# A change to a kernel

A Trainium2 kernel in Tile. Each change is traced through the code before it is run; then its result is given, and at the end why.

## The inputs

From the reference program:

~~~python
D_MODEL = 1024
BATCH = 1
SEQ = 512
DEPTH = 2
N_MIXERS = 2
N_A = (DEPTH + 1) // 2
N_B = DEPTH // 2
HG_HEAD_DIM = 128
HG_HEADS = D_MODEL // HG_HEAD_DIM
HG_DIM = HG_HEADS * HG_HEAD_DIM
HG_CHUNK = 64
D_INNER = 2 * D_MODEL
SSM_HEAD_DIM = 64
SSM_HEADS = D_INNER // SSM_HEAD_DIM
SSM_GROUPS = 8
SSM_HPG = SSM_HEADS // SSM_GROUPS
SSM_STATE = 128
SSM_CONV = 5
SSD_CHUNK = 128
GN = SSM_GROUPS * SSM_STATE
CONV_DIM = D_INNER + 2 * GN
B_PROJ = 2 * D_INNER + 2 * GN + 2 * SSM_HEADS
D_FF = ((8 * D_MODEL // 3 + 255) // 256) * 256
FFN_CONV = 3
EPS = 1e-6
kernel_name = "hgrn2_mamba2_convglu_bidir_hybrid"
_first_inputs = setup_inputs
_narrow_inputs = setup_inputs
~~~

The reference program's inputs, by name, type and shape:

~~~text
x: float32 [1, 512, 1024]
norm1_w: float32 [2, 1024]
norm2_w: float32 [2, 1024]
a_w_in: float32 [1, 1024, 5120]
a_lb_logits: float32 [3, 1024]
a_norm_w: float32 [1, 128]
a_w_out: float32 [1, 1024, 1024]
b_w_in: float32 [1, 1024, 6208]
b_conv_w: float32 [1, 5, 4096]
b_conv_b: float32 [1, 4096]
b_dt_bias: float32 [1, 2, 32]
b_a_log: float32 [1, 2, 32]
b_d_skip: float32 [1, 32]
b_norm_w: float32 [1, 2048]
b_w_out: float32 [1, 2048, 1024]
ffn_w_in: float32 [2, 1024, 5632]
ffn_conv_w: float32 [2, 3, 2816]
ffn_conv_b: float32 [2, 2816]
ffn_w_out: float32 [2, 2816, 1024]
final_norm_w: float32 [1024]
~~~

## The kernel

This version passes the check below.

~~~python
from collections import deque
from contextlib import ExitStack
import concourse.bass as bass
import concourse.tile as tile
from concourse import mybir
from concourse._compat import with_exitstack
from concourse.masks import make_identity
F32 = mybir.dt.float32
F32R = mybir.dt.float32r
I32 = mybir.dt.int32
U8 = mybir.dt.uint8
AF = mybir.ActivationFunctionType
ALU = mybir.AluOpType
PSUM = bass.MemoryType.PSUM
DRAM = bass.MemoryType.DRAM
P = 128
Q = 32
T = 512
NB = T // P
D = 1024
ND = D // P
EPS = 1e-6
HGH = 8
DI = 2048
NG = 8
NH = 32
DFF = 2816
NFF = DFF // P
FHALF = (12, 10)
HEADS = ((66, 136), (90, 170), (133, 209), (169, 250), (213, 292), (248, 315), (293, 353), (314, 368))
HSTEPS = (1, 1, 2, 3, 4, 5, 6, 7, 8.3, 9.5, 10, 11, 12)
MAMBA = [(c[0], int(c[1:])) for c in "p0 z0 p1 z1 p2 z2 o1 p3 o1 z3 o2 p4 z4 o2 p5 z5 o2 p6 z6 p7 z7 o8".split()]
STEPS = (33, 44, 45, 50, 53, 57, 61, 66, 71, 77, 78, 81, 89)
LATE = {0: 18, 3: 2, 5: 3, 6: 3}
DTCOL = 64
SZ = 3
ARTANH = (0.11619523831039165, 0.1085165786592581, 0.14296291676788242, 0.19999850679099573, 0.33333333668798704)
def fl(t):
    return t.rearrange("p a b -> p (a b)")
def view(ap, offset, dims):
    return bass.AP(tensor=ap.tensor, offset=ap.offset + offset, ap=[ap.ap[0], *dims])
@with_exitstack
def tile_trunk(ctx: ExitStack, tc: tile.TileContext, x, norm1_w, norm2_w, a_w_in, a_lb_logits, a_norm_w, a_w_out,
               b_w_in, b_conv_w, b_conv_b, b_dt_bias, b_a_log, b_d_skip, b_norm_w, b_w_out,
               ffn_w_in, ffn_conv_w, ffn_conv_b, ffn_w_out, final_norm_w, out):
    nc = tc.nc
    V, A, G, PE = nc.vector, nc.scalar, nc.gpsimd, nc.tensor
    cst = ctx.enter_context(tc.tile_pool(name="cst", bufs=1))
    wp = ctx.enter_context(tc.tile_pool(name="wp", bufs=2))
    ps = ctx.enter_context(tc.tile_pool(name="ps", bufs=3, space=PSUM))
    dram = ctx.enter_context(tc.tile_pool(name="dram", bufs=1, space=DRAM))
    def proj_ps():
        return ps.tile([P, T], F32, tag="pp", name="pp", bufs=3)
    def misc_ps():
        return ps.tile([P, T], F32, tag="pm", name="pm", bufs=5)
    ident = cst.tile([P, P], F32, name="ident")
    make_identity(nc, ident)
    ones = cst.tile([P, P], F32, name="ones")
    V.memset(ones, 1.0)
    nhalf = cst.tile([P, NB], F32, name="nhalf")
    A.activation(nhalf, ones[:, 0:NB], AF.Copy, scale=-0.5)
    h = [cst.tile([P, T], F32, name=f"h{d}") for d in range(ND)]
    uhi = [cst.tile([P, T], F32R, name=f"uhi{d}") for d in range(ND)]
    ulo = [cst.tile([P, T], F32R, name=f"ulo{d}") for d in range(ND)]
    rbc = cst.tile([P, T], F32, name="rbc")
    ssum = cst.tile([P, T], F32, name="ssum")
    rtok = cst.tile([P, NB], F32, name="rtok")
    masks = {}
    colp = cst.tile([P, 4, P], F32, name="colp")
    coln = cst.tile([P, 16], F32, name="coln")
    dtbias = cst.tile([P, 1], F32, name="dtbias")
    nega = cst.tile([P, 1], F32, name="nega")
    lb = cst.tile([P, 8], F32, name="lb")
    olb = cst.tile([P, 8], F32, name="olb")
    W_N1 = (4, 0)
    def col(w, i):
        return (coln if w[0] == 4 else colp[:, w[0], :])[:, w[1] + i:w[1] + i + 1]
    def pv(p):
        return p.rearrange("p (a b) -> p a b", b=P)
    def bmask(m):
        return m.unsqueeze(1).to_broadcast([P, NB, m.shape[1]])
    plan, ready = deque(), deque()
    def want(key, parts, nk):
        for k0 in range(0, nk, 4):
            plan.append((key, [x[k0 * P:min(nk, k0 + 4) * P] for x in parts]))
    def want_out(key, w_out, k0, nk):
        for c in range(4):
            want((key, c), [w_out[k0 * P:(k0 + nk) * P, c * 256:(c + 1) * 256]], nk)
    def load(parts):
        nk = parts[0].shape[0] // P
        raw = wp.tile([P, 4, 256], F32, tag="raw", name="raw", bufs=3)
        c0 = 0
        for src in parts:
            n = src.shape[1]
            nc.sync.dma_start(raw[:, :nk, c0:c0 + n], src.rearrange("(k p) c -> p k c", p=P))
            c0 += n
        return raw, nk, c0
    def halves(raw, nk, c0):
        hi = wp.tile([P, 4, 256], F32R, tag="whi", name="whi", bufs=4)
        lo = wp.tile([P, 4, 256], F32R, tag="wlo", name="wlo", bufs=4)
        r = raw[:, :nk, :c0]
        A.copy(hi[:, :nk, :c0], r)
        V.tensor_tensor(lo[:, :nk, :c0], r, hi[:, :nk, :c0].bitcast(F32), ALU.subtract)
        return hi, lo
    def fetch(n):
        while plan and len(ready) < n:
            k, parts = plan.popleft()
            ready.append((k, halves(*load(parts))))
    def take(key, ahead=2):
        got = []
        while (ready or plan) and (ready[0][0] if ready else plan[0][0]) == key:
            if not ready:
                k, parts = plan.popleft()
                ready.append((k, halves(*load(parts))))
            got.append(ready.popleft()[1])
        assert got, key
        fetch(ahead)
        def part(i, k, c0, n=P):
            return got[k // 4][i][:, k % 4, c0:c0 + n]
        return part
    def mm3(dst, lhi, llo, rhi, rlo, start, stop):
        PE.matmul(dst, lhi, rhi, start=start, stop=False)
        PE.matmul(dst, lhi, rlo, start=False, stop=False)
        PE.matmul(dst, llo, rhi, start=False, stop=stop)
    def proj_ch(p, w, c0):
        yield from proj_chs([(p, w, c0)])
    def proj_chs(ps):
        for k in range(ND):
            for p, w, c0 in ps:
                mm3(p, w(0, k, c0), w(1, k, c0), uhi[k], ulo[k], k == 0, k == ND - 1)
            if k % 2:
                yield 2 * len(ps)
    def proj_tok(p, w, blks):
        for i, b in enumerate(blks):
            bs = slice(b * P, b * P + P)
            for k in range(ND):
                mm3(p[:, i * 256:(i + 1) * 256], uhi[k][:, bs], ulo[k][:, bs], w(0, k, 0, 256), w(1, k, 0, 256),
                    k == 0, k == ND - 1)
                if k % 4 == 3:
                    yield 2
    def weave(fill, jobs, t=0):
        todo = sorted(((t, i) for i, (_, times) in enumerate(jobs) for t in times), reverse=True)
        for c in fill:
            t += c
            while todo and todo[-1][0] <= t:
                next(jobs[todo.pop()[1]][0], None)
        while todo:
            next(jobs[todo.pop()[1]][0], None)
    def run(g):
        for _ in g:
            pass
    def prep(d, w, tmp):
        split(d, w, h[d])
        squares(d, tmp)
    def split(d, w, src):
        A.activation(uhi[d], src, AF.Copy, scale=col(w, d))
        V.scalar_tensor_tensor(ulo[d], src, col(w, d), uhi[d].bitcast(F32), ALU.mult, ALU.subtract)
    def squares(d, tmp, ts=slice(0, T), add=True):
        if d == 0:
            A.activation(ssum[:, ts], h[d][:, ts], AF.Square)
        else:
            sq = tmp.tile([P, T], F32, tag="pr", name="sq", bufs=2)
            A.activation(sq[:, ts], h[d][:, ts], AF.Square)
            if not add:
                return sq
            V.tensor_tensor(ssum[:, ts], ssum[:, ts], sq[:, ts], ALU.add)
    def stats(tmp, blocks=range(NB), more=()):
        pst = misc_ps()
        for b in blocks:
            for n, s in enumerate((ssum, *more)):
                for j in range(0, P, Q):
                    PE.matmul(pst[j:j + Q, b:b + 1], s[:, b * P + j:b * P + j + Q], ones[:, 0:1],
                              start=n == 0, stop=n == len(more))
        bs = slice(blocks[0], blocks[-1] + 1)
        ms = tmp.tile([P, NB], F32, tag="ms", name="ms", bufs=2)
        V.tensor_scalar(ms[:, bs], pst[:, bs], 1.0 / D, EPS, ALU.mult, ALU.add)
        G.tensor_tensor(rtok[:, bs], ms[:, bs], nhalf[:, bs], ALU.pow)
    def spread(tmp):
        dg = tmp.tile([P, T], F32, tag="pr", name="dg", bufs=2)
        for b in range(NB):
            V.tensor_scalar(dg[:, b * P:(b + 1) * P], ident, rtok[:, b:b + 1], None, ALU.mult)
        pb = misc_ps()
        PE.matmul(pb, ones, dg, start=True, stop=True)
        A.copy(rbc, pb)
    def out_proj(key, yhi, ylo, after):
        nk = len(yhi)
        for c in range(4):
            w = take((key, c))
            for i in range(2):
                d = 2 * c + i
                p = proj_ps()
                for k in range(nk):
                    mm3(p, w(0, k, i * P), w(1, k, i * P), yhi[k], ylo[k], k == 0, k == nk - 1)
                    if k % 2:
                        yield 2
                V.tensor_tensor(h[d], h[d], p, ALU.add)
                if after is not None:
                    after(d)
    w_in = a_w_in[0]
    for j in range(HGH // 2):
        for i in range(5):
            want(("a", j, i), [w_in[:, 1024 * i + 256 * j:1024 * i + 256 * (j + 1)]], ND)
    want_out("ao0", a_w_out[0], 0, 6)
    want_out("ao1", a_w_out[0], 6, 2)
    def want_ffn(l):
        w_in, f = ffn_w_in[l], 0
        for n in FHALF:
            for f0 in range(f, f + n, 2):
                want((l, "g", f0), [w_in[:, f0 * P:f0 * P + 256]], ND)
                want((l, "v", f0), [w_in[:, DFF + f0 * P:DFF + f0 * P + 256]], ND)
            want_out((l, f), ffn_w_out[l], f, n)
            f += n
    want_ffn(0)
    w_in = b_w_in[0]
    nout = 0
    for step in MAMBA:
        g = step[1]
        if step[0] == "p":
            want(("bc", g), [w_in[:, 4096 + P * g:4096 + P * (g + 1)], w_in[:, 5120 + P * g:5120 + P * (g + 1)]], ND)
            if g == 0:
                want("dt", [w_in[:, 6144:6208]] * 2, ND)
            want(("x", g), [w_in[:, 2048 + 256 * g:2048 + 256 * (g + 1)]], ND)
        elif step[0] == "z":
            want(("z", g), [w_in[:, 256 * g:256 * (g + 1)]], ND)
        else:
            for n in range(g):
                k, c = min(nout // 4 * 2, 6), nout % 4
                k1 = min(k + 2, 7)
                want((("bo", k), c), [b_w_out[0][2 * k * P:2 * k1 * P, c * 256:(c + 1) * 256]], 2 * (k1 - k))
                nout += 1
    assert nout == 16
    want_out(("bo", 7), b_w_out[0], 14, 2)
    want_ffn(1)
    xp_ctx = ExitStack()
    ip = xp_ctx.enter_context(tc.tile_pool(name="inp", bufs=1, reuse_waits="tile"))
    xt = ip.tile([P, 4, NB, 256], F32, name="xt")
    rows = ip.tile([P, 4, P], F32, name="rows")
    n1 = ip.tile([16, P], F32, name="n1")
    nc.scalar.dma_start(n1, norm1_w.rearrange("l (d p) -> (l d) p", p=P))
    def load_x(c):
        nc.sync.dma_start(xt[:, c], x[0, :, c * 256:(c + 1) * 256].rearrange("(b p) f -> p b f", p=P))
    def rowload(g, r, src):
        n = src.shape[0]
        nc.sync.dma_start(rows[r:r + n, g, :], src)
        return (g, r)
    load_x(0)
    parts = [plan.popleft()[1] for _ in range(4)]
    raws = [None] * 4
    raws[0] = load(parts[0])
    load_x(1)
    raws[2] = load(parts[2])
    load_x(2)
    load_x(3)
    raws[1] = load(parts[1])
    W_LB = rowload(0, 24, a_lb_logits.rearrange("l (d p) -> (l d) p", p=P))
    W_N2 = rowload(0, 0, norm2_w.rearrange("l (d p) -> (l d) p", p=P))
    W_FN = rowload(0, 16, final_norm_w.rearrange("(d p) -> d p", p=P))
    W_AN = rowload(0, 48, a_norm_w)
    W_BN = rowload(0, 49, b_norm_w.rearrange("l (d p) -> (l d) p", p=P))
    W_CB = rowload(0, 65, b_conv_b.rearrange("l (d p) -> (l d) p", p=P))
    cw = b_conv_w[0].rearrange("k (d p) -> (k d) p", p=P)
    rowload(1, 0, cw[0:P])
    rowload(2, 0, cw[P:160])
    fw = ffn_conv_w.rearrange("l k (d p) -> l (k d) p", p=P)
    W_FW = [rowload(2, 32, fw[0]), rowload(3, 0, fw[1])]
    W_FB = rowload(3, 66, ffn_conv_b.rearrange("l (d p) -> (l d) p", p=P))
    for r in (0, 64):
        nc.sync.dma_start(dtbias[r:r + 64], b_dt_bias[0].rearrange("a (b c) -> (a b) c", c=1))
        nc.sync.dma_start(nega[r:r + 64], b_a_log[0].rearrange("a (b c) -> (a b) c", c=1))
    raws[3] = load(parts[3])
    def convcol(tap, i):
        return colp[:, 1 + tap // 4, (tap % 4) * 32 + i:(tap % 4) * 32 + i + 1]
    def first_masks():
        si = ip.tile([P, P], I32, name="si")
        ti = ip.tile([P, P], I32, name="ti")
        G.iota(si, pattern=[[0, P]], base=0, channel_multiplier=1)
        G.iota(ti, pattern=[[1, P]], base=0, channel_multiplier=0)
        xf = ip.tile([P, Q], F32, name="xf")
        ge = ip.tile([P, Q], F32, name="ge")
        V.tensor_tensor(mU, si, ti, ALU.is_le)
        si, ti = si[:, 0:Q], ti[:, 0:Q]
        V.tensor_tensor(si, si, ti, ALU.bitwise_xor)
        V.tensor_scalar(si, si, Q - 1, None, ALU.bitwise_and)
        V.tensor_copy(xf, si)
        masks[0] = cst.tile([P, Q], U8, name="m0")
        V.tensor_scalar(masks[0], xf, 0.0, None, ALU.is_equal)
        for m in (2, 4, 8, 16):
            masks[m] = cst.tile([P, Q], U8, name=f"m{m}")
            V.tensor_scalar(ge, xf, float(m), None, ALU.is_ge)
            V.scalar_tensor_tensor(masks[m], xf, float(2 * m), ge, ALU.is_lt, ALU.mult)
    def params():
        for g, n in enumerate((97, 128, 98, 110)):
            pt = misc_ps()
            PE.transpose(pt[:, :n], rows[:n, g, :], ident[:n, :n])
            V.tensor_copy(colp[:, g, :n], pt[:, :n])
        l0, l1, l2 = (colp[:, 0, W_LB[1] + 8 * i:W_LB[1] + 8 * i + 8] for i in range(3))
        lmx = ip.tile([P, 8], F32, name="lmx")
        lex = ip.tile([P, 3, 8], F32, name="lex")
        lsm = ip.tile([P, 8], F32, name="lsm")
        V.tensor_tensor(lmx, l0, l1, ALU.max)
        V.tensor_tensor(lmx, lmx, l2, ALU.max)
        for i, l in enumerate((l0, l1, l2)):
            V.tensor_tensor(lex[:, i, :], l, lmx, ALU.subtract)
        yield
        A.activation(fl(lex), fl(lex), AF.Exp)
        A.activation(nega, nega, AF.Exp)
        V.tensor_scalar(nega, nega, -1.0, None, ALU.mult)
        V.tensor_tensor(lsm, lex[:, 0, :], lex[:, 1, :], ALU.add)
        V.tensor_tensor(lsm, lsm, lex[:, 2, :], ALU.add)
        V.reciprocal(lsm, lsm)
        V.tensor_tensor(lb, lex[:, 0, :], lsm, ALU.mult)
        V.tensor_scalar(olb, lb, -1.0, 1.0, ALU.mult, ALU.add)
    px = {}
    def come(*ds):
        for d in ds:
            px[d] = misc_ps()
            for b in range(NB):
                PE.transpose(px[d][:, b * P:(b + 1) * P], xt[:, d // 2, b, (d % 2) * P:(d % 2 + 1) * P], ident)
    def stay(*ds):
        for d in ds:
            V.tensor_copy(h[d], px[d])
    first = [proj_ps(), proj_ps(), proj_ps(), misc_ps()]
    def first_products(t, k0, nk, w):
        for k in range(k0, k0 + nk):
            for i in range(2):
                ws = slice(i * P, (i + 1) * P)
                mm3(first[2 * t + i], w[0][:, k % 4, ws], w[1][:, k % 4, ws], uhi[k], ulo[k], k == 0, k == ND - 1)
    mU = cst.tile([P, P], U8, name="mU")
    with tc.manual_schedule(engines={mybir.EngineType.PE, mybir.EngineType.DVE, mybir.EngineType.Activation}):
        pt = misc_ps()
        for _ in range(16):
            PE.transpose(pt[:, P:2 * P], ident, ident)
        first_masks()
        PE.transpose(pt[:, :16], n1, ident[:16, :16])
        V.tensor_copy(coln, pt[:, :16])
        come(0, 1, 2, 3)
        split(0, W_N1, px[0])
        split(1, W_N1, px[1])
        w = halves(*raws[0])
        first_products(0, 0, 2, w)
        stay(0, 1)
        come(4, 5)
        split(2, W_N1, px[2])
        split(3, W_N1, px[3])
        first_products(0, 2, 2, w)
        stay(2, 3)
        come(6, 7)
        w = halves(*raws[2])
        split(4, W_N1, px[4])
        split(5, W_N1, px[5])
        first_products(1, 0, 4, w)
        stay(4, 5)
        w = halves(*raws[1])
        split(6, W_N1, px[6])
        split(7, W_N1, px[7])
        first_products(0, 4, 4, w)
        stay(6, 7)
        w = halves(*raws[3])
        fetch(2)
        sq = ip.tile([P, 4, 256], F32, name="sq")
        sqs = ip.tile([P, NB], F32, name="sqs")
        for b in range(NB):
            A.activation(sq, xt[:, :, b, :], AF.Square, accum_out=sqs[:, b:b + 1])
        lower = params()
        next(lower)
        first_products(1, 4, 2, w)
        ms = ip.tile([P, NB], F32, name="ms")
        V.tensor_scalar(ms, sqs, 1.0 / D, EPS, ALU.mult, ALU.add)
        G.tensor_tensor(rtok, ms, nhalf, ALU.pow)
        spread(ip)
        run(lower)
        first_products(1, 6, 2, w)
        fetch(4)
    xp_ctx.close()
    def hgrn2():
        st = ExitStack()
        pool = st.enter_context(tc.tile_pool(name="hg", bufs=1, reuse_waits="tile"))
        yhi = [pool.tile([P, T], F32R, name=f"yhi{i}") for i in range(HGH)]
        ylo = [pool.tile([P, T], F32R, name=f"ylo{i}") for i in range(HGH)]
        def t2k(tag, bufs, name=None):
            return pool.tile([P, T], F32, tag=tag, name=name or tag, bufs=bufs)
        heads = {}
        def proj_pair(j):
            q, F = [], []
            if j > 0:
                wq = take(("a", j, 0))
            for i in range(2):
                if j == 0:
                    p = first[i]
                else:
                    p = proj_ps()
                    yield from proj_ch(p, wq, i * P)
                t = t2k("pr", 2)
                V.tensor_tensor(t, p, rbc, ALU.mult)
                s = t2k("sg_", 1)
                A.activation(s, t, AF.Sigmoid)
                q.append(t2k("q", 3))
                V.tensor_tensor(q[i], t, s, ALU.mult)
                F.append(pool.tile([P, 2, T], F32, tag="F", name="F", bufs=2))
            def gate(i, dr, w, p=None):
                if p is None:
                    p = proj_ps()
                    yield from proj_ch(p, w, i * P)
                t = t2k("pr", 2)
                V.tensor_tensor(t, p, rbc, ALU.mult)
                A.activation(t, t, AF.Sigmoid)
                hd = 2 * j + i
                V.tensor_scalar(F[i][:, dr, :], t, olb[:, hd:hd + 1], lb[:, hd:hd + 1], ALU.mult, ALU.add)
            wf = take(("a", j, 1)) if j > 0 else None
            for i in range(2):
                yield from gate(i, 0, wf, first[2 + i] if j == 0 else None)
            wb = take(("a", j, 2))
            for i in range(2):
                yield from gate(i, 1, wb)
            g = []
            v = pool.tile([P, NB, 256], F32, tag="v", name="v", bufs=2)
            for i in range(2):
                heads[2 * j + i] = (q[i], F[i], v, g)
            wv = take(("a", j, 3))
            for c in range(2):
                p = proj_ps()
                yield from proj_tok(p, wv, (2 * c, 2 * c + 1))
                for b in range(2):
                    A.activation(v[:, 2 * c + b, :], p[:, b * 256:(b + 1) * 256], AF.Copy,
                                 scale=rtok[:, 2 * c + b:2 * c + b + 1])
            wg = take(("a", j, 4))
            for i in range(2):
                p = proj_ps()
                yield from proj_ch(p, wg, i * P)
                t = t2k("pr", 2)
                V.tensor_tensor(t, p, rbc, ALU.mult)
                s = t2k("sg_", 1)
                A.activation(s, t, AF.Sigmoid)
                g.append(t2k("g", 3))
                V.tensor_tensor(g[i], t, s, ALU.mult)
        def mix(hd):
            q, F, v, g = heads[hd]
            i = hd % 2
            KF, QB, QF, KB = range(4)
            kq = pool.tile([P, 4, T], F32, tag="kq", name="kq", bufs=2)
            A.activation(kq[:, KF, :], F[:, 0, :], AF.Copy, scale=-1.0, bias=1.0)
            A.activation(kq[:, KB, :], F[:, 1, :], AF.Copy, scale=-1.0, bias=1.0)
            V.tensor_tensor(kq[:, QF, :], q, F[:, 0, :], ALU.mult)
            V.tensor_tensor(kq[:, QB, :], q, F[:, 1, :], ALU.mult)
            at0 = t2k("at0", 2)
            atd = pool.tile([P, NB, Q], F32, tag="atd", name="atd", bufs=2)
            def strips(lhs, rhs, p):
                for b in range(NB):
                    for j in range(0, P, Q):
                        PE.matmul(p[j:j + Q, b * Q:(b + 1) * Q], lhs(b * P + j), rhs(b * P + j), start=True, stop=True)
            def pq(p):
                return p[:, 0:P].rearrange("p (a b) -> p a b", b=Q)
            ks = t2k("km", 2)
            V.tensor_tensor(ks, kq[:, KF, :], kq[:, KB, :], ALU.add)
            p0 = misc_ps()
            strips(lambda o: ks[:, o:o + Q], lambda o: q[:, o:o + Q], p0)
            yield
            tot = F
            m = 1
            while m < P:
                n2 = T // (2 * m)
                pl = misc_ps()
                if m < Q:
                    km = t2k("km", 2)
                    A.copy(km.rearrange("p (a b c) -> p a b c", b=2, c=m),
                           view(kq, 0, [[2 * m, n2], [3 * T + m, 2], [1, m]]))
                    strips(lambda o: km[:, o:o + Q],
                           lambda o: view(kq, T + o, [[2 * m, Q // (2 * m)], [T + m, 2], [1, m]]), pl)
                    if m == 1:
                        A.copy(atd, pq(pl))
                        V.copy_predicated(atd, bmask(masks[0]), pq(p0))
                    else:
                        V.copy_predicated(atd, bmask(masks[m]), pq(pl))
                elif m == Q:
                    half = ((0, KF, QF, Q), (Q, KB, QB, 0), (2 * Q, KF, QF, 3 * Q), (3 * Q, KB, QB, 2 * Q))
                    for b in range(NB):
                        for j, k, r, t in half:
                            PE.matmul(pl[j:j + Q, b * Q:(b + 1) * Q], kq[:, k, b * P + j:b * P + j + Q],
                                      kq[:, r, b * P + t:b * P + t + Q], start=True, stop=True)
                    for j, k, r, t in half:
                        A.copy(pv(at0[j:j + Q])[:, :, t:t + Q], pq(pl)[j:j + Q])
                    for j in range(0, P, Q):
                        V.tensor_copy(pv(at0[j:j + Q])[:, :, j:j + Q], atd[j:j + Q])
                else:
                    for b in range(NB):
                        PE.matmul(pl[0:64, b * P + 64:b * P + 128], kq[:, KF, b * P:b * P + 64],
                                  kq[:, QF, b * P + 64:b * P + 128], start=True, stop=True)
                        PE.matmul(pl[64:128, b * P:b * P + 64], kq[:, KB, b * P + 64:b * P + 128],
                                  kq[:, QB, b * P:b * P + 64], start=True, stop=True)
                    A.copy(pv(at0[0:64])[:, :, 64:128], pv(pl[0:64])[:, :, 64:128])
                    A.copy(pv(at0[64:128])[:, :, 0:64], pv(pl[64:128])[:, :, 0:64])
                w = T // m
                def tv(half):
                    return view(tot, half, [[w, 2], [2, n2], [0, m]])
                qk2 = view(kq, QF * T + m, [[T, 2], [2 * m, n2], [1, m]])
                kq1 = view(kq, 0, [[T, 2], [2 * m, n2], [1, m]])
                V.tensor_tensor(qk2, qk2, tv(0), ALU.mult)
                V.tensor_tensor(kq1, kq1, tv(1), ALU.mult)
                nt = pool.tile([P, 2, n2], F32, tag=f"tot{m}", name=f"tot{m}", bufs=2 if m > 2 else 1)
                V.tensor_tensor(nt, view(tot, 0, [[w, 2], [2, n2]]), view(tot, 1, [[w, 2], [2, n2]]), ALU.mult)
                tot = nt
                m *= 2
                yield
            kt, blocks = [], ((0, 1, 2), (3, 2, 1))
            for a, bl in zip((KF, KB), blocks):
                pl = misc_ps()
                for n, b in enumerate(bl):
                    PE.transpose(pl[:, n * P:(n + 1) * P], kq[:, a, b * P:(b + 1) * P], ident)
                kt.append(pool.tile([P, 3 * P], F32, tag="kt", name="kt", bufs=2))
                A.copy(kt[-1], pl[:, 0:3 * P])
            yield
            states = {}
            for dr, bl in enumerate(blocks):
                pl = misc_ps()
                for n, b in enumerate(bl):
                    PE.matmul(pl[:, n * P:(n + 1) * P], kt[dr][:, n * P:(n + 1) * P], v[:, b, i * P:(i + 1) * P],
                              start=True, stop=True)
                sd = pool.tile([P, 3, P], F32, tag="sd", name="sd", bufs=2)
                A.copy(sd[:, 0, :], pl[:, 0:P])
                for n in (1, 2):
                    V.scalar_tensor_tensor(sd[:, n, :], sd[:, n - 1, :], tot[:, dr, bl[n]:bl[n] + 1],
                                           pl[:, n * P:(n + 1) * P], ALU.mult, ALU.add)
                for n, b in enumerate(bl):
                    states[dr, b + 1 - 2 * dr] = sd[:, n, :]
            yield
            yield
            po = misc_ps()
            for t in range(NB):
                ts = slice(t * P, (t + 1) * P)
                parts = [(at0[:, ts], v[:, t, i * P:(i + 1) * P])]
                parts += [(kq[:, a, ts], states[dr, t]) for dr, a in ((0, QF), (1, QB)) if (dr, t) in states]
                for n, (l, r) in enumerate(parts):
                    PE.matmul(po[:, ts], l, r, start=n == 0, stop=n == len(parts) - 1)
            on = t2k("on", 1)
            ss = pool.tile([P, NB], F32, tag="ss", name="ss", bufs=2)
            for t in range(NB):
                A.activation(on[:, t * P:(t + 1) * P], po[:, t * P:(t + 1) * P], AF.Square, accum_out=ss[:, t:t + 1])
            V.tensor_scalar(ss, ss, 1.0 / P, EPS, ALU.mult, ALU.add)
            rs = pool.tile([P, NB], F32, tag="rs", name="rs", bufs=2)
            G.tensor_tensor(rs, ss, nhalf, ALU.pow)
            for t in range(NB):
                A.activation(on[:, t * P:(t + 1) * P], po[:, t * P:(t + 1) * P], AF.Copy, scale=rs[:, t:t + 1])
            yield
            pt = misc_ps()
            for t in range(NB):
                PE.transpose(pt[:, t * P:(t + 1) * P], on[:, t * P:(t + 1) * P], ident)
            y = t2k("y", 1)
            V.scalar_tensor_tensor(y, pt, col(W_AN, 0), g[i], ALU.mult, ALU.mult)
            A.copy(yhi[hd], y)
            V.tensor_tensor(ylo[hd], y, yhi[hd].bitcast(F32), ALU.subtract)
            yield
        def fill():
            for j in range(HGH // 2):
                yield from proj_pair(j)
            yield from out_proj("ao0", yhi[:6], ylo[:6], None)
        jobs = [(mix(i), [a + (b - a) * f / 13 for f in HSTEPS]) for i, (a, b) in enumerate(HEADS)]
        with tc.manual_schedule(engines={mybir.EngineType.PE}):
            weave(fill(), jobs, 32)
        run(out_proj("ao1", yhi[6:], ylo[6:], lambda d: prep(d, (W_N2[0], W_N2[1]), pool)))
        stats(pool)
        spread(pool)
        st.close()
    def ffn(l, last, fin):
        st = ExitStack()
        pool = st.enter_context(tc.tile_pool(name="ffn", bufs=1, reuse_waits="tile"))
        gp = [pool.tile([P, T + 2], F32, name=f"gp{i}") for i in range(2)]
        for g in gp:
            V.memset(g[:, 0:1], 0.0)
            V.memset(g[:, T + 1:T + 2], 0.0)
        def gate(f, p):
            g = gp[f % 2]
            V.tensor_tensor(g[:, 1:T + 1], p, rbc, ALU.mult)
            c = pool.tile([P, T], F32, tag="c", name="c", bufs=2)
            A.activation(c, g[:, 0:T], AF.Identity, scale=col(W_FW[l], f), bias=col(W_FB, l * NFF + f))
            for k in (1, 2):
                V.scalar_tensor_tensor(c, g[:, k:k + T], col(W_FW[l], k * NFF + f), c, ALU.mult, ALU.add)
            s = pool.tile([P, T], F32, tag="s", name="s", bufs=3)
            A.activation(s, c, AF.Silu)
            V.tensor_tensor(s, s, rbc, ALU.mult)
            return s
        def val(s, p):
            V.tensor_tensor(s, s, p, ALU.mult)
            yh = pool.tile([P, T], F32R, tag="yh", name="yh", bufs=13)
            yl = pool.tile([P, T], F32R, tag="yl", name="yl", bufs=13)
            A.copy(yh, s)
            V.tensor_tensor(yl, s, yh.bitcast(F32), ALU.subtract)
            return yh, yl
        def proj(w, i):
            p = proj_ps()
            run(proj_ch(p, w, i * P))
            return p
        f = 0
        for n, out_fn in zip(FHALF, (lambda key, yh, yl, pool: run(out_proj(key, yh, yl, None)), last)):
            ys = []
            f0 = f
            while f < f0 + n:
                wg = take((l, "g", f))
                if f == 0:
                    wv = take((l, "v", f))
                    pg, pv = [proj_ps(), proj_ps()], [misc_ps(), misc_ps()]
                    run(proj_chs([(p, w, i * P) for pair, w in ((pg, wg), (pv, wv)) for i, p in enumerate(pair)]))
                    gs = [gate(f + i, pg[i]) for i in range(2)]
                else:
                    gs = [gate(f + i, proj(wg, i)) for i in range(2)]
                    wv = take((l, "v", f))
                    pv = [None, None]
                for i in range(2):
                    ys.append(val(gs[i], proj(wv, i) if pv[i] is None else pv[i]))
                f += 2
            out_fn((l, f0), [y[0] for y in ys], [y[1] for y in ys], pool)
        if fin is not None:
            fin(pool)
        st.close()
    def mamba():
        st = ExitStack()
        pool = st.enter_context(tc.tile_pool(name="mb", bufs=1, reuse_waits="tile"))
        NR = 2 * NH
        H = T // 2
        def t2k(tag, bufs):
            return pool.tile([P, T], F32, tag=tag, name=tag, bufs=bufs)
        col_t = pool.tile([P, NB, NR], F32, name="col_t")
        ec_t = pool.tile([P, NB, NR], F32, name="ec_t")
        dec_t = pool.tile([P, NB, NR], F32, name="dec_t")
        dt_t = pool.tile([P, NB, NR], F32, name="dt_t")
        al_b = pool.tile([P, NR, NB], F32, name="al_b")
        dsk = pool.tile([P, NH], F32, name="dsk")
        ac_d = dram.tile([NR, T], F32, name="ac_d")
        al_d = dram.tile([NR, NB], F32, name="al_d")
        nc.gpsimd.dma_start(dsk, b_d_skip.to_broadcast([P, NH]))
        xp = [pool.tile([P, T + 4], F32, name=f"xp{i}") for i in range(2)]
        for t in xp:
            V.memset(t[:, 0:2], 0.0)
            V.memset(t[:, T + 2:T + 4], 0.0)
        def conv(p, i, ch, tag, bufs):
            t = xp[i % 2]
            V.tensor_tensor(t[:, 2:T + 2], p, rbc, ALU.mult)
            c = t2k(tag, bufs)
            A.activation(c, t[:, 0:T], AF.Identity, scale=convcol(0, ch), bias=col(W_CB, ch))
            for k in range(1, 5):
                V.scalar_tensor_tensor(c, t[:, k:k + T], convcol(k, ch), c, ALU.mult, ALU.add)
            A.activation(c, c, AF.Silu)
            return c
        def r128(tag, bufs=2):
            return t2k(tag, bufs)[:, 0:H]
        def steps(x1):
            bias, na = dtbias, nega
            e, s, s2, acc = r128("sz", SZ), r128("th", 1), r128("pr"), r128("E1")
            V.tensor_scalar(x1, x1, bias, None, ALU.add)
            A.activation(e, x1, AF.Abs)
            A.activation(e, e, AF.Exp, scale=-1.0)
            V.tensor_scalar(s, e, 2.0, None, ALU.add)
            V.reciprocal(s, s)
            V.tensor_tensor(s, s, e, ALU.mult)
            V.tensor_tensor(s2, s, s, ALU.mult)
            V.tensor_scalar(acc, s2, ARTANH[0], None, ALU.mult)
            for k in ARTANH[1:]:
                V.scalar_tensor_tensor(acc, acc, k, s2, ALU.add, ALU.mult)
            V.scalar_tensor_tensor(s, acc, 1.0, s, ALU.add, ALU.mult)
            V.tensor_scalar(x1, x1, 0.0, None, ALU.max)
            dt = r128("E0")
            V.scalar_tensor_tensor(dt, s, 2.0, x1, ALU.mult, ALU.add)
            la, cu = r128("R", 4), r128("R", 4)
            V.tensor_scalar(la, dt, na, None, ALU.mult)
            V.tensor_scalar(e, dt, 1e-38, None, ALU.max)
            A.activation(e, e, AF.Ln)
            al = pool.tile([P, 2], F32, name="al")
            for r0 in range(0, P, NR):
                fw, bw = slice(r0, r0 + NH), slice(r0 + NH, r0 + NR)
                for b in range(2):
                    bs = slice(b * P, (b + 1) * P)
                    V.tensor_tensor_scan(cu[fw, bs], ones[fw], la[fw, bs], 0.0, ALU.mult, ALU.add)
                    rev = [[-1, P]]
                    V.tensor_tensor_scan(view(cu[bw], b * P + P - 1, rev), ones[bw], view(la[bw], b * P + P - 1, rev),
                                         0.0, ALU.mult, ALU.add)
                V.tensor_copy(al[fw], view(cu[fw], P - 1, [[P, 2]]))
                V.tensor_copy(al[bw], view(cu[bw], 0, [[P, 2]]))
            for i in range(2):
                nc.sync.dma_start(ac_d[:, i * H:(i + 1) * H], cu[i * NR:(i + 1) * NR])
                nc.sync.dma_start(al_d[:, 2 * i:2 * i + 2], al[i * NR:(i + 1) * NR])
            nc.sync.dma_start(al_b, al_d.rearrange("(o a) b -> o a b", o=1).to_broadcast([P, NR, NB]))
            V.tensor_tensor(e, e, cu, ALU.subtract)
            yield
            for src, dst, fn in ((cu, ec_t, AF.Exp), (e, col_t, AF.Copy), (dt, dt_t, AF.Copy)):
                pt = misc_ps()
                for b in range(2):
                    PE.transpose(pt[:, b * P:(b + 1) * P], src[:, b * P:(b + 1) * P], ident)
                A.activation(dst.rearrange("p (i b) r -> p b i r", b=2),
                             pt[:, 0:T // 2].rearrange("p (b i r) -> p b i r", b=2, r=NR), fn)
            V.tensor_tensor(dec_t, col_t, al_b.rearrange("p r b -> p b r"), ALU.add)
            A.activation(fl(dec_t), fl(dec_t), AF.Exp)
            A.activation(fl(al_b), fl(al_b), AF.Exp)
        groups = {}
        def proj_group(g):
            wbc = take(("bc", g))
            r = []
            pd = None
            for i, (tag, bufs, ch) in enumerate((("sb", 1, 16 + g), ("sc", 2, 24 + g))):
                p = proj_ps()
                if g == 0 and i == 0:
                    pd = proj_ps()
                    wd = take("dt")
                    yield from proj_chs([(p, wbc, 0), (pd, wd, 0)])
                else:
                    yield from proj_ch(p, wbc, i * P)
                r.append(conv(p, i, ch, tag, bufs))
                if pd is not None and i == 0:
                    x1 = r128("cb", 1)
                    for n in range(2):
                        rs = slice(n * NR, (n + 1) * NR)
                        hs = slice(n * H, (n + 1) * H)
                        V.tensor_tensor(x1[rs], pd[rs, hs], rbc[rs, hs], ALU.mult)
            wx = take(("x", g))
            for i in range(2):
                p = proj_ps()
                yield from proj_ch(p, wx, i * P)
                r.append(conv(p, i, 2 * g + i, "sx", 2))
                if g == 0 and i == 0:
                    step0 = steps(x1)
                    next(step0)
                    groups["steps"] = step0
            z = []
            groups[g] = (*r, z)
        def proj_z(g):
            z = groups[g][4]
            wz = take(("z", g))
            for c in range(2):
                p = proj_ps()
                yield from proj_tok(p, wz, (2 * c, 2 * c + 1))
                z.append(t2k("sz", SZ))
                for b in range(2):
                    bs = slice(b * 256, (b + 1) * 256)
                    A.activation(z[c][:, bs], p[:, bs], AF.Silu, scale=rtok[:, 2 * c + b:2 * c + b + 1])
        def h4(ap):
            return ap.rearrange("p n (h e) -> p n h e", e=64)
        def mix(g):
            sb, sc, sx0, sx1, z = groups[g]
            hs = 4 * g
            b_t = pool.tile([P, NB, P], F32, tag="bt", name="bt", bufs=1)
            pt = misc_ps()
            for b in range(NB):
                PE.transpose(pt[:, b * P:(b + 1) * P], sb[:, b * P:(b + 1) * P], ident)
            A.copy(fl(b_t), pt)
            pcb = misc_ps()
            for b in range(NB):
                bs = slice(b * P, (b + 1) * P)
                PE.matmul(pcb[:, bs], sb[:, bs], sc[:, bs], start=True, stop=True)
            cb = t2k("cb", 1)
            A.copy(cb, pcb)
            yield
            x_t = pool.tile([P, NB, 256], F32, tag="xt", name="xt", bufs=1)
            for c in range(2):
                pt = misc_ps()
                for b in range(2):
                    for i, sx in enumerate((sx0, sx1)):
                        o = b * 256 + i * P
                        tb = 2 * c + b
                        PE.transpose(pt[:, o:o + P], sx[:, tb * P:(tb + 1) * P], ident)
                A.copy(fl(x_t[:, 2 * c:2 * c + 2, :]), pt)
            yield
            def hv(t, c0, n, dr):
                return t[:, c0:c0 + n, dr * NH + hs:dr * NH + hs + 4].unsqueeze(3).to_broadcast([P, n, 4, 64])
            def weights(j):
                hd = hs + j
                e2 = []
                for dr in range(2):
                    r = t2k("R", 4)
                    nc.sync.dma_start(r, ac_d[dr * NH + hd:dr * NH + hd + 1, :].to_broadcast([P, T]))
                    e = t2k(f"E{dr}", 2)
                    for b in range(NB):
                        bs = slice(b * P, (b + 1) * P)
                        A.activation(e[:, bs], r[:, bs], AF.Identity, bias=col_t[:, b, dr * NH + hd:dr * NH + hd + 1])
                    e2.append(e)
                V.copy_predicated(pv(e2[1]), bmask(mU), pv(e2[0]))
                A.activation(e2[1], e2[1], AF.Exp)
                V.tensor_tensor(e2[0], e2[1], cb, ALU.mult)
                return e2[0]
            ws = []
            xds = []
            for dr in range(2):
                xd = pool.tile([P, 3, 256], F32, tag="xd", name="xd", bufs=2)
                V.tensor_tensor(h4(xd), h4(x_t[:, dr:dr + 3, :]), hv(dec_t, dr, 3, dr), ALU.mult)
                xds.append(xd)
            hin = []
            for dr in range(2):
                yield
                hi = pool.tile([P, 3, 256], F32, tag=f"hin{dr}", name="hin", bufs=1)
                pa, pb = misc_ps(), misc_ps()
                order = (0, 1, 2) if dr == 0 else (2, 1, 0)
                dsts = (pa[:, 0:256], pa[:, 256:512], pb[:, 0:256])
                for dst, c in zip(dsts, order):
                    PE.matmul(dst, b_t[:, dr + c, :], xds[dr][:, c, :], start=True, stop=True)
                for n, c in enumerate(order):
                    dst = dsts[n]
                    if n == 0:
                        A.copy(hi[:, c, :], dst)
                    else:
                        prev = order[n - 1]
                        r0 = dr * NH + hs
                        e = al_b[:, r0:r0 + 4, dr + c].unsqueeze(2).to_broadcast([P, 4, 64])
                        V.tensor_tensor(hi[:, c, :].rearrange("p (h e) -> p h e", e=64),
                                        hi[:, prev, :].rearrange("p (h e) -> p h e", e=64), e, ALU.mult)
                        V.tensor_tensor(hi[:, c, :], hi[:, c, :], dst, ALU.add)
                hin.append(hi)
                ws.append(weights(dr))
            cd = pool.tile([P, NB], F32, tag="cd", name="cd", bufs=2)
            th = t2k("th", 1)
            for b in range(NB):
                bs = slice(b * P, (b + 1) * P)
                V.scalar_tensor_tensor(th[:, bs], cb[:, bs], 1.0, ident, ALU.mult, ALU.mult, accum_out=cd[:, b:b + 1])
            dx = pool.tile([P, NB, 4], F32, tag="dx", name="dx", bufs=2)
            V.tensor_tensor(dx, dt_t[:, :, NH + hs:NH + hs + 4], cd.unsqueeze(2).to_broadcast([P, NB, 4]), ALU.mult)
            V.tensor_tensor(dx, dx, dsk[:, hs:hs + 4].unsqueeze(1).to_broadcast([P, NB, 4]), ALU.add)
            y = pool.tile([P, NB, 256], F32, tag="y", name="y", bufs=1)
            V.tensor_tensor(h4(y), h4(x_t), dx.unsqueeze(3).to_broadcast([P, NB, 4, 64]), ALU.mult)
            py = [misc_ps(), misc_ps()]
            for j in range(4):
                yield
                w = ws[j]
                for b in range(NB):
                    o = (b % 2) * 256 + j * 64
                    for i in (0, 64):
                        PE.matmul(py[b // 2][i:i + 64, o:o + 64], w[:, b * P + i:b * P + i + 64],
                                  x_t[:, b, j * 64:(j + 1) * 64], start=True, stop=True)
                dr, c0 = j // 2, 2 * (j % 2)
                cs = [c for c in range(c0, c0 + 2) if (c > 0 if dr == 0 else c < NB - 1)]
                po = misc_ps()
                for i, c in enumerate(cs):
                    PE.matmul(po[:, i * 256:(i + 1) * 256], sc[:, c * P:(c + 1) * P],
                              hin[dr][:, c - 1 if dr == 0 else c, :], start=True, stop=True)
                k = len(cs)
                t = t2k("pr", 2)
                tv = t.rearrange("p (n f) -> p n f", f=256)[:, 0:k, :]
                V.tensor_tensor(h4(tv), h4(po.rearrange("p (n f) -> p n f", f=256)[:, 0:k, :]),
                                hv(ec_t, cs[0], k, dr), ALU.mult)
                V.tensor_tensor(y[:, cs[0]:cs[0] + k, :], y[:, cs[0]:cs[0] + k, :], tv, ALU.add)
                if j < 2:
                    ws.append(weights(j + 2))
            ss = pool.tile([P, NB], F32, tag="ss", name="ss", bufs=2)
            for c in range(2):
                yv = fl(y[:, 2 * c:2 * c + 2, :])
                V.tensor_tensor(yv, yv, py[c], ALU.add)
                V.tensor_tensor(yv, yv, z[c], ALU.mult)
                for b in range(2):
                    bs = slice(b * 256, (b + 1) * 256)
                    A.activation(z[c][:, bs], yv[:, bs], AF.Square, accum_out=ss[:, 2 * c + b:2 * c + b + 1])
            V.tensor_scalar(ss, ss, 1.0 / 256, EPS, ALU.mult, ALU.add)
            rs = pool.tile([P, NB], F32, tag="rs", name="rs", bufs=2)
            G.tensor_tensor(rs, ss, nhalf, ALU.pow)
            for b in range(NB):
                A.activation(y[:, b, :], y[:, b, :], AF.Copy, scale=rs[:, b:b + 1])
            yield
            yield
            yield
            yield
            yhi, ylo = [], []
            for i in range(2):
                yhi.append(pool.tile([P, T], F32R, tag="yh", name="yh", bufs=6))
                ylo.append(pool.tile([P, T], F32R, tag="yl", name="yl", bufs=6))
                pt = misc_ps()
                for b in range(NB):
                    PE.transpose(pt[:, b * P:(b + 1) * P], y[:, b, i * P:(i + 1) * P], ident)
                n = col(W_BN, 2 * g + i)
                A.activation(yhi[i], pt, AF.Copy, scale=n)
                V.scalar_tensor_tensor(ylo[i], pt, n, yhi[i].bitcast(F32), ALU.mult, ALU.subtract)
            ys[g] = (yhi, ylo)
            yield
        ys = {}
        def out_part(g0, g1, after):
            return out_proj(("bo", g0), [y for g in range(g0, g1) for y in ys[g][0]],
                            [y for g in range(g0, g1) for y in ys[g][1]], after)
        def outs():
            for k in (0, 2, 4):
                yield from out_part(k, k + 2, None)
            yield from out_part(6, 7, None)
        out_work = outs()
        def fill():
            done = 0
            for kind, g in MAMBA:
                if kind == "p":
                    yield from proj_group(g)
                elif kind == "z":
                    yield from proj_z(g)
                else:
                    done += g
                    while out_at[0] < out_units(done):
                        c = next(out_work)
                        out_at[0] += c
                        yield c
            yield from out_work
        def out_units(n):
            return 8 * min(n, 12) + 4 * max(n - 12, 0)
        out_at = [0]
        def step_columns():
            run(groups["steps"])
            yield
        jobs, t, nout = [(step_columns(), [DTCOL])], 0, 0
        for kind, g in MAMBA:
            if kind == "p":
                if g == 0:
                    t += 8
                jobs.append((mix(g), [t + LATE.get(g, 0) + o for o in STEPS]))
                t += 32
            elif kind == "z":
                t += 16
            else:
                t += out_units(nout + g) - out_units(nout)
                nout += g
        with tc.manual_schedule(engines={mybir.EngineType.PE}):
            weave(fill(), jobs)
        run(out_part(7, 8, lambda d: prep(d, (W_N2[0], W_N2[1] + 8), pool)))
        stats(pool)
        spread(pool)
        st.close()
    def last_out(key, yhi, ylo, pool):
        o = [pool.tile([P, D], F32, tag="o", name="o", bufs=NB) for _ in range(NB)]
        nk, po = len(yhi), [None]
        def finish(d, p, ts, blocks):
            V.tensor_tensor(h[d][:, ts], h[d][:, ts], p[:, ts], ALU.add)
            sq = squares(d, pool, ts, d < ND - 1)
            A.activation(h[d][:, ts], h[d][:, ts], AF.Copy, scale=col(W_FN, d))
            to = po[0]
            yield
            if d == ND - 1:
                stats(pool, blocks, (sq,))
            for b in blocks:
                PE.transpose(to[b][:, d % 4 * P:(d % 4 + 1) * P], h[d][:, b * P:(b + 1) * P], ident)
            if d == ND // 2 - 1:
                for b in blocks:
                    A.copy(o[b][:, 0:D // 2], to[b])
            if d == ND - 1:
                lo, hi = slice(0, D // 2), slice(D // 2, D)
                for b in blocks:
                    r = rtok[:, b:b + 1]
                    V.tensor_scalar(o[b][:, lo], o[b][:, lo], r, None, ALU.mult)
                    A.activation(o[b][:, hi], to[b], AF.Copy, scale=r)
                    for ds in (lo, hi):
                        nc.sync.dma_start(out[0, b * P:(b + 1) * P, ds], o[b][:, ds])
        left = iter(())
        with tc.manual_schedule(engines={mybir.EngineType.PE}):
            for c in range(4):
                w = take((key, c))
                if c % 2 == 0:
                    po = [[misc_ps() for _ in range(NB)]]
                for n in range(1 if c < 3 else 2):
                    blocks = range(NB) if c < 3 else range(2 * n, 2 * n + 2)
                    ts = slice(blocks[0] * P, (blocks[-1] + 1) * P)
                    for i in range(2):
                        p = proj_ps()
                        for k in range(nk):
                            mm3(p[:, ts], w(0, k, i * P), w(1, k, i * P), yhi[k][:, ts], ylo[k][:, ts],
                                k == 0, k == nk - 1)
                            if k == nk // 2:
                                run(left)
                        left = finish(2 * c + i, p, ts, blocks)
                        next(left)
            run(left)
    def next_stats(pool):
        stats(pool)
        spread(pool)
    hgrn2()
    ffn(0, lambda key, yh, yl, pool: run(out_proj(key, yh, yl, lambda d: prep(d, (W_N1[0], W_N1[1] + 8), pool))), next_stats)
    mamba()
    ffn(1, last_out, None)
_INS = ['x', 'norm1_w', 'norm2_w', 'a_w_in', 'a_lb_logits', 'a_norm_w', 'a_w_out', 'b_w_in', 'b_conv_w', 'b_conv_b',
        'b_dt_bias', 'b_a_log', 'b_d_skip', 'b_norm_w', 'b_w_out', 'ffn_w_in', 'ffn_conv_w', 'ffn_conv_b',
        'ffn_w_out', 'final_norm_w']
_OUTS = [((1, 512, 1024), 'float32')]
def kernel(**inputs):
    import numpy as _np
    import concourse.bacc as _bacc
    import concourse.tile as _tile
    from concourse import mybir as _mybir
    from concourse.bass_utils import run_bass_kernel_spmd as _run
    nc = _bacc.Bacc("TRN2", target_bir_lowering=False, num_devices=1)
    arrays, args = {}, []
    for name in _INS:
        a = _np.ascontiguousarray(inputs[name])
        arrays[f"in_{name}_dram"] = a
        args.append(nc.dram_tensor(f"in_{name}_dram", a.shape, _mybir.dt.from_np(a.dtype), kind="ExternalInput").ap())
    for i, (shape, dtype) in enumerate(_OUTS):
        dt = _mybir.dt.from_np(_np.dtype(dtype))
        args.append(nc.dram_tensor(f"out_{i}_dram", shape, dt, kind="ExternalOutput").ap())
    with _tile.TileContext(nc) as tc:
        tile_trunk(tc, *args)
    r = _run(nc, [arrays], core_ids=[0])
    got = tuple(r.results[0][f"out_{i}_dram"] for i in range(len(_OUTS)))
    return got[0]
~~~

## The check

Each version is built for the chip and then run in the instruction-level simulator with its race detector on. The run must end, and the outputs must be finite and agree with the reference within bounds. A version can fail by a data race, a semaphore race, a deadlock, NaN or inf, wrong values, a read of memory that it has not written, or a refusal by the build. The simulator fills memory that was never written with NaN and refuses most reads of bytes that still belong to an earlier tile. Tile gives a tile its slot at its first write; tiles of one tag take their slots in the order in which the code first writes them, while other ready work may be reordered; a deadlock over slots is found when the kernel is built.

## Change 1, to the kernel above

~~~diff
--- before.py
+++ after.py
@@ -30,7 +30,7 @@
 HEADS = ((66, 136), (90, 170), (133, 209), (169, 250), (213, 292), (248, 315), (293, 353), (314, 368))
 HSTEPS = (1, 1, 2, 3, 4, 5, 6, 7, 8.3, 9.5, 10, 11, 12)
 MAMBA = [(c[0], int(c[1:])) for c in "p0 z0 p1 z1 p2 z2 o1 p3 o1 z3 o2 p4 z4 o2 p5 z5 o2 p6 z6 p7 z7 o8".split()]
-STEPS = (33, 44, 45, 50, 53, 57, 61, 66, 71, 77, 78, 81, 89)
+STEPS = (33, 44, 45, 50, 53, 58, 63, 70, 89)
 LATE = {0: 18, 3: 2, 5: 3, 6: 3}
 DTCOL = 64
 SZ = 3
@@ -657,7 +657,7 @@
                 V.scalar_tensor_tensor(acc, acc, k, s2, ALU.add, ALU.mult)
             V.scalar_tensor_tensor(s, acc, 1.0, s, ALU.add, ALU.mult)
             V.tensor_scalar(x1, x1, 0.0, None, ALU.max)
-            dt = r128("E0")
+            dt = r128("E0", 5)
             V.scalar_tensor_tensor(dt, s, 2.0, x1, ALU.mult, ALU.add)
             la, cu = r128("R", 4), r128("R", 4)
             V.tensor_scalar(la, dt, na, None, ALU.mult)
@@ -765,7 +765,7 @@
                 for dr in range(2):
                     r = t2k("R", 4)
                     nc.sync.dma_start(r, ac_d[dr * NH + hd:dr * NH + hd + 1, :].to_broadcast([P, T]))
-                    e = t2k(f"E{dr}", 2)
+                    e = t2k(f"E{dr}", (5, 2)[dr])
                     for b in range(NB):
                         bs = slice(b * P, (b + 1) * P)
                         A.activation(e[:, bs], r[:, bs], AF.Identity, bias=col_t[:, b, dr * NH + hd:dr * NH + hd + 1])
@@ -812,29 +812,29 @@
             V.tensor_tensor(dx, dx, dsk[:, hs:hs + 4].unsqueeze(1).to_broadcast([P, NB, 4]), ALU.add)
             y = pool.tile([P, NB, 256], F32, tag="y", name="y", bufs=1)
             V.tensor_tensor(h4(y), h4(x_t), dx.unsqueeze(3).to_broadcast([P, NB, 4, 64]), ALU.mult)
+            ws += [weights(j) for j in (2, 3)]
+            for dr in range(2):
+                yield
+                for c0 in (0, 2):
+                    cs = [c for c in range(c0, c0 + 2) if (c > 0 if dr == 0 else c < NB - 1)]
+                    po = misc_ps()
+                    for i, c in enumerate(cs):
+                        PE.matmul(po[:, i * 256:(i + 1) * 256], sc[:, c * P:(c + 1) * P],
+                                  hin[dr][:, c - 1 if dr == 0 else c, :], start=True, stop=True)
+                    k = len(cs)
+                    t = t2k("pr", 2)
+                    tv = t.rearrange("p (n f) -> p n f", f=256)[:, 0:k, :]
+                    V.tensor_tensor(h4(tv), h4(po.rearrange("p (n f) -> p n f", f=256)[:, 0:k, :]),
+                                    hv(ec_t, cs[0], k, dr), ALU.mult)
+                    V.tensor_tensor(y[:, cs[0]:cs[0] + k, :], y[:, cs[0]:cs[0] + k, :], tv, ALU.add)
+            yield
             py = [misc_ps(), misc_ps()]
-            for j in range(4):
-                yield
-                w = ws[j]
-                for b in range(NB):
+            for b in range(NB):
+                for j in range(4):
                     o = (b % 2) * 256 + j * 64
                     for i in (0, 64):
-                        PE.matmul(py[b // 2][i:i + 64, o:o + 64], w[:, b * P + i:b * P + i + 64],
+                        PE.matmul(py[b // 2][i:i + 64, o:o + 64], ws[j][:, b * P + i:b * P + i + 64],
                                   x_t[:, b, j * 64:(j + 1) * 64], start=True, stop=True)
-                dr, c0 = j // 2, 2 * (j % 2)
-                cs = [c for c in range(c0, c0 + 2) if (c > 0 if dr == 0 else c < NB - 1)]
-                po = misc_ps()
-                for i, c in enumerate(cs):
-                    PE.matmul(po[:, i * 256:(i + 1) * 256], sc[:, c * P:(c + 1) * P],
-                              hin[dr][:, c - 1 if dr == 0 else c, :], start=True, stop=True)
-                k = len(cs)
-                t = t2k("pr", 2)
-                tv = t.rearrange("p (n f) -> p n f", f=256)[:, 0:k, :]
-                V.tensor_tensor(h4(tv), h4(po.rearrange("p (n f) -> p n f", f=256)[:, 0:k, :]),
-                                hv(ec_t, cs[0], k, dr), ALU.mult)
-                V.tensor_tensor(y[:, cs[0]:cs[0] + k, :], y[:, cs[0]:cs[0] + k, :], tv, ALU.add)
-                if j < 2:
-                    ws.append(weights(j + 2))
             ss = pool.tile([P, NB], F32, tag="ss", name="ss", bufs=2)
             for c in range(2):
                 yv = fl(y[:, 2 * c:2 * c + 2, :])
@@ -848,9 +848,6 @@
             G.tensor_tensor(rs, ss, nhalf, ALU.pow)
             for b in range(NB):
                 A.activation(y[:, b, :], y[:, b, :], AF.Copy, scale=rs[:, b:b + 1])
-            yield
-            yield
-            yield
             yield
             yhi, ylo = [], []
             for i in range(2):
~~~

### Trace

1. The diff, hunk by hunk.
 - `STEPS` goes from 13 times to 9.
 - `dt = r128("E0", 5)`: tag E0 in pool `mb`, from 2 slots to 5.
 - `e = t2k(f"E{dr}", (5, 2)[dr])`: E0 gets 5, E1 stays at 2.
 - In `mix`, `weights(2)` and `weights(3)` move before the cross-chunk products. Those products run as two steps with two `po` (tag pm) and two `t` (tag pr) each. `py` (tag pm) is written in one later step, b outer and j inner.
 - Three bare `yield`s are removed.

2. Step count. The new yields of `mix` are: after `cb`, after `x_t`, two in the `hin` loop, two in the new `dr` loop, one before `py`, one after the scaling of `y`, and one at the end, which makes nine. The nine times match. Call 4 (50) makes hin 0 and weights 0. Call 5 (53) makes hin 1, weights 1, `cd`, `dx`, `y` and weights 2 and 3. Calls 6 (58) and 7 (63) do the cross products, call 8 (70) does `py` and the norm, and call 9 (89) sets `ys[g]`. Time 89 was also the last before, so `out_part` finds each `ys[g]` where it did.

3. Does `z[c]` exist when call 8 runs? The bases from the jobs loop are 26, 56, 104, 162, 232, 299, 363 and 408, with LATE included. Call 8 falls at 96, 126, 174, 232, 302, 369, 433 and 478. The z projections end at 56, 104, 152, 216, 280, 344, 408 and 456. Each precedes its use, so no list index fails.

4. Space. E0 grows by 3 x 2048 = 6144 bytes per partition.
 - `cst`: about 56,864 (three sets of eight 2 KiB tiles are 49,152).
 - `wp`: 12,288 + 16,384 + 16,384 = 45,056.
 - `mb` fixed tiles: 4096 + 1024 + 128 + 4160 = 9408.
 - `mb` tags: sz 6144, th 2048, pr 4096, E1 4096, E0 10,240, R 8192, sb 2048, sc 4096, cb 2048, sx 4096, bt 2048, xt 4096, xd 6144, hin 6144, y 4096, yh and yl 24,576, small ones about 416; together about 94,624.
 
 The total is about 205,950 against 208 KiB = 212,992, the usable figure that the Trainium skill's SBUF page gives. About 7000 bytes remain, and the other large pools are closed by then. It fits.

5. E0 slots. The first writes in code order are dt, then w0 to w3 of group 0, then those of group 1. Every w stays live until call 8. `dt` is last read by the transpose of step_columns at 64; group 0's w0 comes at 76. Five slots hold dt and all four. Group 1's w0 comes at 106, after group 0's `py` at 96 on the PE, whose order is the code order. For groups 6 and 7, the tightest later pair, w0 comes at 458 and `py` at 433. Four live tiles never wait on a later PE instruction. E1 frees at the multiply inside each `weights`, so two slots serve. R frees after its four activations.

6. Single-slot tags across groups 0 and 1, the closest pair (30 units). `cb`: group 1 writes at 89 and group 0's last reads are in call 5, at 79. `bt`: 89 against 79. `xt`: group 1 writes at 100 and group 0's `py` reads at 96. hin0 and hin1: 106 and 109 against 84 and 89 for group 0's `po`. All are ordered forward.

7. Tag `y` needs care: one slot, group 1's first write in call 5 at 109, group 0's last read (the transposes of call 9) at 115. So y(1) waits for PE work that stands later in the code. Could PE work placed between them wait on y(1)? Fill times are even, so call 6 of group 1 (114) is issued before call 9 of group 0 (115, issued at 116).
 - Call 6 issues `po` for cs = [1] and then [2, 3]. Its matmuls read `sc` and `hin[0]`, not y.
 - Each `po` is freed by the multiply into `t`. There are exactly two pr slots and two tiles, and group 0's earlier `t` tiles were consumed into y(0). Both writes need only `po`, `ec_t` and a slot.
 - The adds into y(1) then hold both pr slots, but no third `t` is asked for until call 7 at 119, after the transposes.
 
 Suppose the DVE instead stood blocked at y(1): the PSUM demand would be two `po` and two `pt`, four of five pm slots, pa and pb having been read before. The transposes still run, y(0) is released, and y(1) proceeds. No cycle forms.
 
 For groups 1 and 2, y is read at 145 and rewritten at 157; for 6 and 7, at 452 and 461. Those are forward.

8. Does y(0) itself get finished? Its scaling in call 8 needs `py`, `z(0)` and `rs`, all from work at 96 or before. The transposes at 115 then need yh and yl slots only for their evacuation; those six slots and their times are unchanged.

9. `sz` has three slots: the temporary e of `steps`, then z0[0] and z0[1]. z1[0] takes e's slot; z1[1], near 104, needs z0[0], freed by the Square in call 8 at 96. The PE matmuls behind that stand earlier. For z7 (448 and 456) the z6 tiles are free from 433.

10. PSUM in call 8: two `py` and nothing else live within the mix. Each matmul has `start=True, stop=True` on its own 64 x 64 block, so clearing the written-bits of a bank and quadrant cannot spoil another block: the PSUM page says that only bits are cleared, not data. Blocks with i = 0 and 64 lie in different quadrants; columns o = (b % 2) * 256 + j * 64 cover 0 to 511 once for each pair of blocks. `ws[j]` has list indices 0 to 3 in the order appended, so j matches the head. The reads of each `py` tile follow all 16 of its blocks through Tile's dependencies.

11. Values. The old map was dr = j // 2, c0 = 2 * (j % 2). The new loops give (0,[1]), (0,[2,3]), (1,[0,1]), (1,[2]), the same lists. The `hin` index `c - 1` or `c` is the same, and `tv` covers only the k written chunks. `y` receives the cross terms before `py`, as earlier. `weights(2)` and `weights(3)` read `cb`, `col_t` and `ac_d`, all written by then: step_columns runs at 64 and group 0's call 5 at 79. No operand changes engine or memory, so no operand rule is newly met.

12. Forecast. The riskiest new access is the pair of `t` tiles in call 6 of group 1, both waiting on y(1) while y(0) is still to be transposed. The two pr slots, together with call 7 coming only after `PE.transpose(... y[:, b, ...])`, close it. Space closes with about 7 KB spare, and E0's five slots cover the longer lives. The version is expected to pass; what risk remains lies in slot scheduling.

Verdict before the run: it passes the check (chance of passing: 88 in 100).

### Result

The version passed the check. It also gave the right result on a Trainium2 chip.

## Why change 1 passed

A near version deadlocked:

~~~text
DeadlockException: Deadlock detected!
Tile xt_7566 (needed by I-7572, InstTensorCopy from kernel.py::758) is waiting for a slot of tag 'xt' (without tag= or offset=, a tile's tag is its name) of pool 'mb' (bufs=1); all of that tag's slots are held by xt_7229.
Tile E0_7738 (needed by I-7739, InstActivation from kernel.py::771) is waiting for a slot of tag 'E0' (without tag= or offset=, a tile's tag is its name) of pool 'mb' (bufs=5); all of that tag's slots are held by E0_7298, E0_7353, E0_7381, E0_7398, E0_7642.
[cut]
~~~

From that version to this one:

~~~diff
--- before.py
+++ after.py
@@ -31,5 +31,5 @@
 HSTEPS = (1, 1, 2, 3, 4, 5, 6, 7, 8.3, 9.5, 10, 11, 12)
 MAMBA = [(c[0], int(c[1:])) for c in "p0 z0 p1 z1 p2 z2 o1 p3 o1 z3 o2 p4 z4 o2 p5 z5 o2 p6 z6 p7 z7 o8".split()]
-STEPS = (33, 44, 45, 50, 55, 60, 66, 81, 89)
+STEPS = (33, 44, 45, 50, 53, 58, 63, 70, 89)
 LATE = {0: 18, 3: 2, 5: 3, 6: 3}
 DTCOL = 64
~~~

The place that decides it is the single slot of `x_t` (tag "xt", `bufs=1`) between groups 0 and 1. Group 0 still reads it in its `py` matmuls. Group 1's copies into its own `x_t` must wait for those reads, and the PE runs in code order.

With `STEPS = (33, 44, 45, 50, 53, 58, 63, 70, 89)` and bases 26 and 56, group 0's `py` comes at 26 + 70 = 96 and group 1's `x_t` at 56 + 44 = 100. The release stands first.

The near version differs only in `STEPS`: its eighth time is 81, so `py` comes at 107. Group 1's copy at 100 then waits for matmuls issued later. At 106 group 1's `hin` matmuls, which read `xds` made from the new `x_t`, stand ahead of that `py` on the PE. This closes the cycle.

The message names xt_7566 waiting while xt_7229 holds the only slot; they are likely the tiles of groups 1 and 0. The E0 line fits as a consequence: likely group 0's four weights and group 1's first fill the five slots, and `py` cannot free the four.

The rule (slot reuse against a code-ordered PE queue) comes from the code and the message.

The trace in hindsight. The forecast was right. Step 6 decided it with "xt: group 1 writes at 100 and group 0's `py` reads at 96"; step 5 closes E0 (106 against 96). The bases and call times recount.

Step 4, "small ones about 416", recounts: with 32-byte padding `al`, `cd`, `dx`, `ss` and `rs` add to 352, and the two `ms` slots that `stats(pool)` takes in this pool add 64. The total is 205,952 and about 6,900 bytes remain.

Step 12 ranks the `t` tiles waiting on y(1) as the riskiest access. The near run instead failed with xt first in its message, where the passing margin is only four units. The pass settles the doubt about y(1) and the space sum for this build; the reported chip run also gave the right result.

To carry over. When steps of interleaved generators on a code-ordered PE are merged or retimed, compare, for each single-slot tag, the time of the earlier group's last PE read with the next group's first write, for the closest pair of groups. Where the write stands first, as for `y` here (109 against 115), check whether PE work ahead of that read depends on the write: for `x_t` in the near version it did, for `y` it did not.
